# A change to a kernel

A Trainium2 kernel in raw Bass. Each change is traced through the code before it is run; then its result is given, and at the end why.

## The inputs

From the reference program:

~~~python
D_MODEL = 1024
BATCH = 1
SEQ = 1024
DEPTH = 1
DEC_BATCH = 1
DEC_SEQ = 256
PAST_LEN = 128
F32 = jnp.float32
HEAD_DIM = 64
MIX_WIDTH = D_MODEL
N_HEADS_A = MIX_WIDTH // (2 * HEAD_DIM)
WIDTH_A = N_HEADS_A * HEAD_DIM
N_HEADS_B = MIX_WIDTH // (2 * HEAD_DIM)
N_KV_B = N_HEADS_B // 4
WIDTH_B = N_HEADS_B * HEAD_DIM
KV_WIDTH_B = N_KV_B * HEAD_DIM
IN_COLS = 3 * WIDTH_A + WIDTH_B + 2 * KV_WIDTH_B
SPLITS = (WIDTH_A, 2 * WIDTH_A, 3 * WIDTH_A, 3 * WIDTH_A + WIDTH_B, 3 * WIDTH_A + WIDTH_B + KV_WIDTH_B)
DILATED_PATTERNS = ((128, 1), (512, 4), (2048, 16))
ROPE_THETA = 500000.0
ROPE_DIMS_A = HEAD_DIM // 4
AXIAL_THETA = 10000.0
GRID_W = 64
Q_BLOCK = 128
N_GROUPS = 4
EXPERTS_PER_GROUP = 8
N_EXPERTS = N_GROUPS * EXPERTS_PER_GROUP
TOP_K_IN_GROUP = 2
D_EXPERT = D_MODEL // 2
MOE_BLOCK = 128
EPS = 1e-6
NEG = -1e30
kernel_name = 'hybrid_dilated_axial_hmoe_encoder'
_drawn_inputs = setup_inputs
def setup_inputs(seed: int = 0) -> dict:
    key = jax.random.key(seed)
    ks = jax.random.split(key, 26)
    D = D_MODEL
    nrm = jax.random.normal
    return {
        'x_prompt': nrm(ks[0], (BATCH, SEQ, D), F32),
        'x_sample': nrm(ks[1], (DEC_BATCH, DEC_SEQ, D), F32),
        'c_prompt': nrm(ks[2], (BATCH, D), F32),
        'c_sample': nrm(ks[3], (DEC_BATCH, D), F32),
        'ln1_g': 1.0 + 0.05 * nrm(ks[4], (DEPTH, D), F32),
        'ln2_g': 1.0 + 0.05 * nrm(ks[5], (DEPTH, D), F32),
        'w_ada': 0.5 * D ** -0.5 * nrm(ks[6], (DEPTH, D, 6 * D), F32),
        'b_ada': 0.02 * nrm(ks[7], (DEPTH, 6 * D), F32),
        'w_in': D ** -0.5 * nrm(ks[8], (DEPTH, D, IN_COLS), F32),
        'w_out': MIX_WIDTH ** -0.5 * nrm(ks[9], (DEPTH, MIX_WIDTH, D), F32),
        'qn_g': 1.0 + 0.05 * nrm(ks[10], (DEPTH, HEAD_DIM), F32),
        'kn_g': 1.0 + 0.05 * nrm(ks[11], (DEPTH, HEAD_DIM), F32),
        'on_a_g': 1.0 + 0.05 * nrm(ks[12], (DEPTH, WIDTH_A), F32),
        'on_b_g': 1.0 + 0.05 * nrm(ks[13], (DEPTH, WIDTH_B), F32),
        'w_rg': D ** -0.5 * nrm(ks[14], (DEPTH, D, N_GROUPS), F32),
        'b_rg': 0.01 * nrm(ks[15], (DEPTH, N_GROUPS), F32),
        'w_re': D ** -0.5 * nrm(ks[16], (DEPTH, D, N_EXPERTS), F32),
        'b_re': 0.01 * nrm(ks[17], (DEPTH, N_EXPERTS), F32),
        'w1': D ** -0.5 * nrm(ks[18], (DEPTH, N_EXPERTS, D, D_EXPERT), F32),
        'w3': D ** -0.5 * nrm(ks[19], (DEPTH, N_EXPERTS, D, D_EXPERT), F32),
        'w2': D_EXPERT ** -0.5 * nrm(ks[20], (DEPTH, N_EXPERTS, D_EXPERT, D), F32),
        'lnf_g': 1.0 + 0.05 * nrm(ks[21], (D,), F32),
        'w_adaf': 0.5 * D ** -0.5 * nrm(ks[22], (D, 2 * D), F32),
        'b_adaf': 0.02 * nrm(ks[23], (2 * D,), F32),
    }
def setup_inputs(seed=0):
    import zlib
    import numpy as np
    out = dict(_drawn_inputs(seed))
    spreads = {}
    factors = {'ln1_g': 4.974,
     'ln2_g': 3.299,
     'qn_g': 8.0,
     'kn_g': 8.0,
     'on_a_g': 4.43,
     'on_b_g': 4.625,
     'b_rg': 37.895,
     'b_re': 8.0}
    for name, (base, spread) in spreads.items():
        noise = np.random.default_rng([zlib.crc32(name.encode()), seed]).standard_normal(out[name].shape)
        drawn = base * np.exp(spread * noise) if base else spread * noise
        out[name] = jnp.asarray(drawn.astype(out[name].dtype))
    for name, factor in factors.items():
        out[name] = (out[name] * factor).astype(out[name].dtype)
    return out
~~~

## The kernel

This version passes the check below. Parts that the changes do not touch are left out, as marked.

~~~python
from contextlib import ExitStack
import numpy as np
import concourse.bass as bass
from concourse import mybir
F32 = mybir.dt.float32
F32R = mybir.dt.float32r
BF16 = mybir.dt.bfloat16
I32 = mybir.dt.int32
ALU = mybir.AluOpType
ACT = mybir.ActivationFunctionType
AX = mybir.AxisListType
P = 128
D = 1024
KC = D // P
# ... lines 15 to 18 left out
HD = 64
NHA = NHB = 8
NKVB = 2
NKH = NHA + NKVB
WA = NHA * HD
IN_COLS = 3 * WA + WA + 2 * NKVB * HD
EPS = 1e-6
NG, EPG, NE, FE = 4, 8, 32, 512
HALF = 512
SCALE = HD ** -0.5
VW = HD + 1
BW = HD + 2
VA = NHA * VW
WIN = 256
NOV = (2 * T) // P - 1
NBLK = NE + NOV
NRAW, NEXTRA = 12, 8
BLOCKS = [(0, 512), (512, 1024), (1024, 1536), (1536, 2048), (2048, 2304)]
class Steps:
    def __init__(self, eng, sem):
        self.eng, self.sem, self.base, self.n = eng, sem, 0, 0
# ... lines 40 to 46 left out
        self.base, self.n = i * per + self.kept, 0
    def leave(self, times):
        assert self.n == self.per, (self.n, self.per)
        self.base, self.n = self.kept + times * self.per, 0
class Memory:
    def __init__(self, nc, ctx, prefix, retired):
        self.nc, self.ctx, self.prefix, self.owned, self.retired = nc, ctx, prefix, [], retired
        ctx.callback(self.release)
    def release(self):
        self.retired.extend(self.owned)
    def block(self):
        self.clear_retired()
        return self.ctx.enter_context(self.nc.Block())
    def clear_retired(self):
        if self.retired:
            self.nc.clear_and_free_semaphores(self.retired)
            self.retired.clear()
    def sb(self, name, shape, dt=F32):
        return self.ctx.enter_context(self.nc.sbuf_tensor(f"{self.prefix}_{name}", shape, dt))
    def ps(self, name, shape=(P, 512), dt=F32):
        return self.ctx.enter_context(self.nc.psum_tensor(f"{self.prefix}_{name}", list(shape), dt))
    def sem(self, name):
        self.owned.append(self.nc.alloc_semaphore(f"{self.prefix}_{name}"))
        return self.owned[-1]
    def sems(self, name, n):
        return [self.sem(f"{name}{i}") for i in range(n)]
def make_identity(nc, eng, ident, sem):
    eng.memset(ident[:], 0.0).then_inc(sem, 1)
# ... lines 75 to 204 stand in the diff
        ident = m.sb("ident", [P, P])
        ss, ms, rstd = m.sb("ss", [P, 2]), m.sb("ms", [P, 2]), m.sb("rstd", [P, 2])
        ss8, ms8, rs8 = m.sb("ss8", [P, 8]), m.sb("ms8", [P, 8]), m.sb("rs8", [P, 8])
        neghalf, eps = m.sb("neghalf", [P, 8]), m.sb("eps", [P, 8])
        tp = m.ps("tp", (P, D))
        pp = [m.ps(f"pp{n}") for n in range(4)]
        names = ("const_made", "ss_ready", "ms_ready", "rstd_ready", "h_mul", "h_ready", "tp_ready",
                 "hi_ready", "hT_ready", "reduced", "ms8_ready", "rs8_ready", "dve_own")
        (const_made, ss_ready, ms_ready, rstd_ready, h_mul, h_ready, tp_ready, hi_ready, hT_ready, reduced,
         ms8_ready, rs8_ready, dve_own) = (m.sem(n) for n in names)
        proj_ready, copied, squared = m.sems("proj_ready", 5), m.sems("copied", 5), m.sems("squared", 5)
# ... lines 216 to 221 left out
        SCALED = [i for i, (v, _) in enumerate(PARTS) if vectors[v][3] is not None]
        NSLOT = len(PARTS) * KC // KS
        ring = m.sb("ring", [P, NR, KS, CW])
        row, norm_w = m.sb("row", [2, 2, CW]), m.sb("norm_w", [2, CW])
        pm = [m.ps(f"pm{i}", (P, HALF)) for i in range(2)]
        PLACES = [(t, n) for t in range(NT) for n in ((3, 4, 0, 1, 2) if t == LAST else (0, 1, 2, 3, 4))]
        PLACE_OF = {place: g for g, place in enumerate(PLACES)}
        ring_loaded, bias_loaded = m.sems("ring_loaded", NR), m.sems("bias_loaded", 2)
        ring_used, scaled, norm_w_loaded, row_stored = (
# ... lines 231 to 237 stand in the diff
        def order(last):
            return (3, 4, 0, 1, 2) if last else (0, 1, 2, 3, 4)
        stores = [(q_dram, 0, WA), (k_dram, 0, WA), (v_dram, 0, VA), (q_dram, WA, WA)]
        @block.sync
        def _(sp):
            def load_x(t, b):
                sp.dma_start(x[:, b, :], x_all[bass.ts(t, P), :]).then_inc(x_loaded[b], 16)
            def load_rope(t, b):
                sp.dma_start(rope[:, b, :], rope_tab[bass.ts(t, P), :]).then_inc(rope_loaded[b], 16)
# ... lines 247 to 254 left out
            def load_bias(i):
                v, part = PARTS[i]
                _, b, c0, norm = vectors[v]
                cols = slice(c0 + part * CW, c0 + (part + 1) * CW)
                if i >= 2:
                    sp.wait_ge(row_stored, 16 * (i - 1))
                sp.dma_start(row[:, i % 2, :], b[cols].unsqueeze(0).to_broadcast([2, CW])).then_inc(bias_loaded[i % 2], 16)
                if i in SCALED:
                    if SCALED.index(i):
                        sp.wait_ge(scaled, SCALED.index(i))
                    sp.dma_start(norm_w[:], norm[part * CW:(part + 1) * CW].unsqueeze(0).to_broadcast([2, CW])).then_inc(norm_w_loaded, 16)
            def store_row(i):
                v, part = PARTS[i]
                if i in SCALED:
                    sp.wait_ge(scaled, SCALED.index(i) + 1)
# ... lines 270 to 275 stand in the diff
            load_bias(1)
            def body(t, b, u, s_next, last):
                peeled = isinstance(t, int)
                if not peeled or t + 2 < NT:
                    sp.wait_ge(h_ready, t + 1)
# ... lines 281 to 287 stand in the diff
                        load_ring(slot + 1)
                        load_ring(slot + 2)
                    if slot >= 2 and slot % 2 == 0 and slot <= NSLOT:
# ... lines 291 to 293 left out
                    if n == 4:
                        sp.wait_ge(staged[4], t + 2)
                        sp.dma_start(k_dram[bass.ts(t, P), WA:WA + 128], stage[:, 1536:1664]).then_inc(stored[4], 16)
                        sp.dma_start(v_dram[bass.ts(t, P), VA:VA + 128], stage[:, 1664:1792]).then_inc(stored[4], 16)
# ... lines 298 to 303 left out
                    rows = values[:].rearrange("p h d -> p (h d)") if n == 2 else stage[:, PLACE[n]]
                    sp.dma_start(dst[bass.ts(t, P), c:c + w], rows).then_inc(stored[n], 16)
                if not peeled or t + 2 < NT:
                    load_rope(t + 2, b)
            tiles(sp, body)
            for n in range(4):
                sp.wait_ge(stored[n], 16 * (NT + 1))
            sp.wait_ge(stored[4], 32 * (NT + 1))
# ... lines 312 to 330 stand in the diff
                    pool.tensor_tensor(ms8[:, 0:w], ss8[:, 0:w], eps[:, 0:w], ALU.add).then_inc(ms8_ready, 1)
                    pool.wait_ge(ms8_ready, 2 * t + j + 1)
                    pool.tensor_tensor(rs8[:, 0:w], ms8[:, 0:w], neghalf[:, 0:w], ALU.pow).then_inc(rs8_ready, 1)
            tiles(pool, body)
        @block.scalar
# ... lines 336 to 355 stand in the diff
                        act.copy(values[:, :, 0:HD], pp[PLACE_OF[t, n] % 4][:].rearrange("p (h d) -> p h d", d=HD)).then_inc(copied[n], 1)
                    else:
                        act.copy(stage[:, PLACE[n]], pp[PLACE_OF[t, n] % 4][:, 0:hi - lo]).then_inc(copied[n], 1)
                    if n >= 3:
                        w = (512, 128)[n - 3]
                        act.wait_ge(staged[7 - n], t + 1)
                        act.activation(sq[:, 0:w], pp[PLACE_OF[t, n] % 4][:, 0:w], ACT.Square, scale=HD ** -0.5).then_inc(squared[n], 1)
# ... lines 363 to 367 left out
            tiles(act, body)
        @block.vector
        def _(dve):
# ... lines 371 to 380 stand in the diff
                dve.tensor_tensor(hT_lo[:, b].rearrange("p k t -> p (k t)"), tp[:],
                                  hT_hi[:, b].rearrange("p k t -> p (k t)").bitcast(F32), ALU.subtract).then_inc(hT_ready, 1)
            def rope_a(t, b, u, n, last):
                v = stage[:, PLACE[n]].rearrange("p (h d) -> p h d", d=HD)
                a, c = (z[:, 0:128].rearrange("p (h d) -> p h d", d=16) for z in (t1, t1[:, 128:256]))
                cos = rope[:, b, 0:16].unsqueeze(1).to_broadcast([P, 8, 16])
                sin = rope[:, b, 16:32].unsqueeze(1).to_broadcast([P, 8, 16])
                dve.wait_ge(copied[n], t + 2)
                dve.wait_ge(staged[(4, 0)[n]], t + 1 + int(last and n == 0))
                dve.wait_ge(rope_loaded[b], (u + 1) * 16)
# ... lines 391 to 395 left out
            def norm_b(t, b, u, n, last):
# ... lines 397 to 414 left out
                for c in range(2):
                    step = dve.tensor_tensor(s5[:, :, :, c, :], v5[:, :, :, 1 - c, :],
# ... lines 417 to 420 left out
            def take_row(i):
                dve.wait_ge(ring_used, (i + 1) * KC // KS)
                dve.wait_ge(bias_loaded[i % 2], 16 * (i // 2 + 1))
                r = row[:, i % 2, :]
                dve.tensor_tensor(r, r, pm[i % 2][0:2, 0:CW], ALU.add).then_inc(group_added, 1)
                for j in range(1, KS):
                    dve.wait_ge(group_added, KS * i + j)
                    dve.tensor_copy(moved[:], pm[i % 2][32 * j:32 * j + 2, 0:CW]).then_inc(group_moved, 1)
                    dve.wait_ge(group_moved, (KS - 1) * i + j)
                    dve.tensor_tensor(r, r, moved[:], ALU.add).then_inc(group_added, 1)
                if i in SCALED:
# ... lines 432 to 443 stand in the diff
                    if n != 2:
                        (norm_b if n >= 3 else rope_a)(t, b, u, n, last)
                    elif not last:
# ... lines 447 to 449 left out
        def _(pe):
            def transposes(t):
                pe.wait_ge(h_ready, t + 1)
# ... lines 453 to 457 left out
            def modulate(i):
                if i >= NSLOT:
                    return
                part, c = divmod(i, KC // KS)
                pe.wait_ge(ring_loaded[i % NR], 16 * (i // NR + 1))
                if part >= 2 and c == 0:
                    pe.wait_ge(group_added, KS * (part - 1))
                for k in range(KS):
# ... lines 466 to 483 stand in the diff
                                           stop=(k == KC - 1 and a is hT_lo))
# ... lines 485 to 490 stand in the diff
            tiles(pe, body)
class Ahead:
    def __init__(self, m):
        self.raw, self.ident = m.sb("raw", [P, NRAW, D]), m.sb("ident", [P, P])
        self.gain = m.sb("gain", [P, KC])
        self.raw_loaded, self.w_loaded = m.sems("raw_loaded", NRAW), m.sems("w_loaded", KC)
        self.o_loaded, self.x_loaded, self.gain_loaded = m.sems("o_loaded", 2), m.sems("x_loaded", 2), m.sem("gain_loaded")
    def load_weights(self, sp, w_out, on_a_g, on_b_g, x_all):
        half = P // 2
        sp.dma_start(self.gain[0:half, :], on_a_g.rearrange("(p k) -> p k", k=KC)).then_inc(self.gain_loaded, 16)
        sp.dma_start(self.gain[half:P, :], on_b_g.rearrange("(p k) -> p k", k=KC)).then_inc(self.gain_loaded, 16)
# ... lines 502 to 508 left out
def stage_dilated(nc, retired, ahead, kT_b, kL_b, v2_b, parts_b, qT_b, ident_f, ident, fold, q_dram, k_dram, v_dram, count_tab, branches, y_dram):
# ... lines 510 to 516 left out
    with ExitStack() as ctx:
# ... lines 518 to 543 left out
        block = m.block()
# ... lines 545 to 557 left out
        def _(sp):
            def load_heads(hp):
                cols, at = slice(hp * P, (hp + 1) * P), slice(hp % 2 * P, (hp % 2 + 1) * P)
# ... lines 561 to 579 left out
            for h in range(NHA):
# ... lines 581 to 597 left out
                if 1 <= h < NHA - 1:
                    if h == 1:
                        sp.wait_ge(zeros_made, 1)
                    first, end = NE + (h - 1) * NOV // (NHA - 2), NE + h * NOV // (NHA - 2)
# ... lines 602 to 607 left out
        def _(pool):
# ... lines 609 to 612 left out
            for h in range(NHA):
                cols = slice(h % 4 * HD, (h % 4 + 1) * HD)
# ... lines 615 to 629 left out
            for kv in range(NKVB):
                step = pool.tensor_tensor(v2_b[:, :, kv, 1, :], q[:, :, kv * HD:(kv + 1) * HD], v2_b[:, :, kv, 0, :].bitcast(F32),
# ... lines 632 to 634 left out
        def _(act):
            def split_hi(h):
                cols = slice(h % 4 * HD, (h % 4 + 1) * HD)
# ... lines 638 to 640 left out
                for c in range(2):
                    step = act.copy(parts_k[:, h % 2, :, c, :], k[:, :, cols])
# ... lines 643 to 908 left out
        block = m.block()
# ... lines 910 to 918 left out
        def halves(dst, u, hh, half):
            c = NT0 // 2
            if hh is not None:
                return dst[:, u % 2, half * c:(half + 1) * c, hh, :], tp[half][:].rearrange("p (c t) -> p c t", t=P)
            return (dst[:, u % 2, 0:2, 2 * half:2 * half + 2, :], tp[half][:].rearrange("p (h c t) -> p c h t", h=2, t=P))
# ... lines 924 to 1232 left out
        w_hi, w_lo = m.sb("w_hi", [P, KC, D], F32R), m.sb("w_lo", [P, KC, D], F32R)
        ring, ring_loaded, gain, ident = ahead.raw, ahead.raw_loaded, ahead.gain, ahead.ident
        raw_loaded, o_loaded, x_loaded, gain_loaded = ahead.w_loaded, ahead.o_loaded, ahead.x_loaded, ahead.gain_loaded
# ... lines 1236 to 1240 left out
        sq, h2T = m.sb("sq", [P, D]), m.sb("h2T", [P, KC, P])
        ss, ms, rstd = m.sb("ss", [P, 1]), m.sb("ms", [P, 1]), m.sb("rstd", [P, 1])
# ... lines 1243 to 1254 left out
        block = m.block()
# ... lines 1256 to 1270 left out
            def load_mods(s):
                for dst, v in ((g1, 2), (sh2, 3), (a2, 4)):
                    sp.dma_start(dst[:], mods[s, v, :].unsqueeze(0).to_broadcast([P, D])).then_inc(mods_loaded, 16)
# ... lines 1274 to 1297 left out
        def _(pool):
            pool.memset(neghalf[:], -0.5).then_inc(consts, 1)
            pool.memset(eps[:], EPS).then_inc(consts, 1)
            pool.wait_ge(consts, 2)
            def body(t, b, u, s):
                pool.wait_ge(ss_ready, t + 1)
                pool.tensor_tensor(ms[:], ss[:], eps[:], ALU.add).then_inc(ms_ready, 1)
                pool.wait_ge(ms_ready, t + 1)
                pool.tensor_tensor(rstd[:], ms[:], neghalf[:], ALU.pow).then_inc(rstd_ready, 1)
            tiles(pool, body)
# ... lines 1308 to 1458 left out
        before = m.sb("before", [P, NT + 1, NE], BF16)
# ... lines 1460 to 1465 left out
        pp = m.ps("pp", (P, (NT + 1) * NE))
# ... lines 1467 to 1470 left out
        block = m.block()
# ... lines 1472 to 1495 left out
        def _(sp):
            for n in range(NEXTRA):
                w, k = (w2[0], FE // P) if n < NEXTRA // 2 else (w3[1], KC)
                rows = slice(n, n + 1) if n < NEXTRA // 2 else slice(2 * n - NEXTRA, 2 * n - NEXTRA + 2)
                sp.dma_start(extra[:, n, :], w.rearrange("(p k) n -> p k n", k=k)[:, rows, :].rearrange("p k n -> p (k n)")
                             ).then_inc(extra_loaded[n], 16)
        @block.scalar
        def _(act):
            act.wait_ge(subbed, 1)
            act.activation(t4[:], t4[:], ACT.Exp).then_inc(exped, 1)
            act.wait_ge(d_ready, 1)
            act.activation(v2[:], v2[:], ACT.Exp).then_inc(e_ready, 1)
# ... lines 1508 to 1595 left out
        def _(pe):
            pe.wait_ge(consts, CONSTS)
            pe.wait_ge(sel_ready, 1)
            pe.matmul(pp[:], ones[:], before[:].rearrange("p t e -> p (t e)"), start=True, stop=False, skip_group_check=True)
            pe.matmul(pp[:, 0:NT * NE], upper[:], sel[:].rearrange("p t e -> p (t e)"), start=False, stop=True,
                      skip_group_check=True).then_inc(pos_ready, 1)
            for n in range(NCH * NT):
                if n % NT == 0:
                    pe.wait_ge(places_ready, n // NT + 1)
                mm = pe.matmul(tp[:, 0:NB2], at_place[:, n, :], in_blk[:, n, :], start=(n == 0), stop=(n == NCH * NT - 1))
            mm.then_inc(tokens_ready, 1)
def stage_experts(nc, retired, xg, x_loaded, ident, raw, raw_loaded, extra, extra_loaded, tokens, overflow, h2_dram, w1, w3, w2, y_dram):
    FC = FE // P
    CH, NSPL = D, 6
    with ExitStack() as ctx:
        m = Memory(nc, ctx, "exp", retired)
        w_hi, w_lo = m.sb("w_hi", [P, NSPL, CH], F32R), m.sb("w_lo", [P, NSPL, CH], F32R)
# ... lines 1613 to 1615 left out
        hT_hi, hT_lo = m.sb("hT_hi", [P, FC, P], F32R), m.sb("hT_lo", [P, FC, P], F32R)
        y = m.sb("y", [P, D])
        pa, pb, thp = m.ps("pa"), m.ps("pb"), m.ps("thp")
        py, txp = m.ps("py", (P, D)), m.ps("txp", (P, D))
# ... lines 1620 to 1627 left out
        block = m.block()
# ... lines 1629 to 1640 left out
        def experts(eng, body, tail=None):
# ... lines 1642 to 1920 left out
def stage_combine(nc, retired, raw, ident, gates, slots, x1, y_dram, mods, out):
    NY, NM, AHEAD = 3, 3, 4
    with ExitStack() as ctx:
# ... lines 1924 to 1926 left out
        ys, sq, res = m.sb("ys", [P, NY, D + 1]), m.sb("sq", [P, D + 1]), m.sb("res", [P, 2, D])
        ms, rstd, neghalf = m.sb("ms", [P, 2]), m.sb("rstd", [P, 2]), m.sb("neghalf", [P, 1])
# ... lines 1929 to 1931 left out
        (eps_made, half_made, gate_ready, mixed, gated, x2_ready, ms_ready, rstd_ready, scaled, res_ready) = (m.sem(n) for n in names)
        y_loaded = m.sems("y_loaded", NT)
        stored, g2_loaded, last_loaded = m.sems("stored", 2), m.sems("g2_loaded", 2), m.sems("last_loaded", 2)
        block = m.block()
        def seq(t):
            return int(t >= NT0)
        def load_mods(eng, s, which):
            for dst, v in which:
                eng.dma_start(dst[:, s, :], mods[s, v, :].unsqueeze(0).to_broadcast([P, D])).then_inc(
                    (g2_loaded if dst is g2 else last_loaded)[s], 16)
        @block.sync
        def _(sp):
            def store(t):
                sp.wait_ge(res_ready, t + 1)
                sp.dma_start(out[t * P:(t + 1) * P, :], res[:, t % 2, :]).then_inc(stored[t % 2], 16)
            load_mods(sp, 0, [(g2, 5)])
            sp.wait_ge(y_loaded[0], 32)
            load_mods(sp, 0, [(af, 7), (shf, 6)])
            for t in range(NT):
                store(t)
            for b in range(2):
                sp.wait_ge(stored[b], 16 * (NT // 2))
# ... lines 1954 to 1974 left out
        def _(act):
            for t in range(NT):
                for i in range(2):
                    step = act.activation(gate[:, t, i, :], ident[:], ACT.Copy, scale=gates[:, i, t:t + 1])
                step.then_inc(gate_ready, 1)
            act.wait_ge(eps_made, 1)
            for t in range(NT):
                if t == 2:
                    load_mods(act, 1, [(g2, 5), (af, 7), (shf, 6)])
                act.wait_ge(x2_ready, t + 1)
                if t:
                    act.wait_ge(ms_ready, t)
                if t >= 2:
                    act.wait_ge(rstd_ready, t - 1)
                act.activation(sq[:], ys[:, t % NY, :], ACT.Square, scale=D ** -0.5, accum_out=ms[:, t % 2:t % 2 + 1]
                               ).then_inc(ms_ready, 1)
# ... lines 1991 to 2018 left out
        def _(pe):
            for t in range(NT):
                pe.wait_ge(gate_ready, t + 1)
                pe.wait_ge(y_loaded[t], 32)
                if t >= NM:
                    pe.wait_ge(gated, t - NM + 1)
                for c in (0, HALF):
                    for i, y in enumerate((ya, yb)):
                        mm = pe.matmul(mix[t % NM][:, c:c + HALF], gate[:, t, i, :], y[:, t, c:c + HALF], start=(i == 0), stop=(i == 1))
                mm.then_inc(mixed, 1)
def hybrid_encoder_kernel(nc, x_all, c_all, ln1_g, ln2_g, w_ada, b_ada, w_in, w_out, qn_g, kn_g, on_a_g, on_b_g,
                          w_rg, b_rg, w_re, b_re, w1, w3, w2, lnf_g, w_adaf, b_adaf, rope_tab, count_tab, out):
    def scratch(name, shape):
        return nc.dram_tensor(name, shape, F32, kind="Internal").ap()
    mods = scratch("mods", (2, 8, D))
    q, k, v = scratch("q", (T, WA + NHB * HD)), scratch("k", (T, NKH * HD)), scratch("v", (T, VA + NKVB * HD))
    branches = scratch("near", (T, NHA, BW)), scratch("far", (S0, NHA, BW))
# ... lines 2036 to 2049 stand in the diff
        kT, kL, v2 = m.sb("kT", [P, NKVB, T], F32R), m.sb("kL", [P, NKVB, T], F32R), m.sb("v2", [P, NT, NKVB, 2, HD], F32R)
        partsB, qTB = m.sb("parts", [P, NHB, 2, HD], F32R), m.sb("qT", [P, NHB // NKVB, P], F32R)
        ident_f, ident, fold = ahead.ident, m.sb("ident", [P, P], F32R), m.sb("fold", [P, HD])
        stage_dilated(nc, retired, ahead, kT, kL, v2, partsB, qTB, ident_f, ident, fold, q, k, v, count_tab, branches, y)
        stage_grouped(nc, retired, ahead, w_out, on_a_g, on_b_g, x_all, kT, kL, v2, partsB, qTB, ident_f, ident, fold, q, branches, o)
    with ExitStack() as ctx:
        m = Memory(nc, ctx, "route", retired)
# ... lines 2057 to 2060 left out
        with ExitStack() as ring_ctx:
            raw, raw_loaded = ahead.raw, ahead.raw_loaded
# ... lines 2063 to 2066 left out
            xg, x_loaded = beside.sb("xg", [P, 2, D]), beside.sems("x_loaded", 2)
# ... lines 2068 to 2086 left out
def count_table():
# ... lines 2088 to 2090 left out
    key, row = np.arange(WIN)[None, :], np.arange(P)[:, None]
# ... lines 2092 to 2119 left out
~~~

## The check

Each version is built for the chip and then run in the instruction-level simulator with its race detector on. The run must end, and the outputs must be finite and agree with the reference within bounds. A version can fail by a data race, a semaphore race, a deadlock, NaN or inf, wrong values, a read of memory that it has not written, or a refusal by the build. The simulator fills memory that was never written with NaN and refuses most reads of bytes that still belong to an earlier tile.

## Change 1, to the kernel above

~~~diff
--- before.py
+++ after.py
@@ -75,130 +75,27 @@
     eng.wait_ge(sem, 1)
     eng.affine_select(out=ident[:], in_=ident[:], compare_op=ALU.not_equal, fill=1.0, base=0,
                       pattern=[[-1, P]], channel_multiplier=1).then_inc(sem, 1)
-def stage_modulation(nc, retired, w_hi, w_lo, cT, first, x_all, c_all, w_ada, b_ada, ln1_g, w_in, rope_tab, qn_g, kn_g, mods):
-    NR = 10
-    WHALF = IN_COLS // 2
-    NV, NC, NWC = 2, 2 * KC, 2 * KC
-    ON_POOL, ROW_AT = (1, 4, 7, 10), 6
-    ON_DVE = [n for n in range(NWC) if n not in ON_POOL]
-    with ExitStack() as ctx:
-        m = Memory(nc, ctx, "mod", retired)
-        ring = m.sb("ring", [P, NR, WHALF])
-        c_sb, norm_w, row = first.sh1[0:2, :], first.a1[0:2, :], first.x[0:2]
-        ident = m.sb("ident", [2, 2])
-        pc = m.ps("pc")
-        pm = [m.ps(f"pm{i}", [2, D]) for i in range(2)]
-        names = ("c_loaded", "silued", "id_made", "cT_ready", "cT_copied", "ring_used", "hi_ready", "lo_ready", "row_ready",
-                 "scaled", "norm_w_loaded", "row_stored", "pad_made", "pool_lo")
-        (c_loaded, silued, id_made, cT_ready, cT_copied, ring_used, hi_ready, lo_ready, row_ready,
-         scaled, norm_w_loaded, row_stored, pad_made, pool_lo) = (m.sem(n) for n in names)
-        ring_loaded = m.sems("ring_loaded", NR)
-        bias_loaded = m.sems("bias_loaded", 2)
-        def split_low(eng, n, made):
-            k, half = divmod(n, 2)
-            cols = slice(half * WHALF, (half + 1) * WHALF)
-            eng.wait_ge(hi_ready, n + 1)
-            eng.tensor_tensor(w_lo[:, k, cols], ring[:, (NC + n) % NR, :], w_hi[:, k, cols].bitcast(F32), ALU.subtract).then_inc(made, 1)
-        block = m.block()
-        @block.sync
-        def _(sp):
-            sp.dma_start(c_sb[:], c_all).then_inc(c_loaded, 16)
-            for n in range(NC + NWC):
-                if n >= NR:
-                    if n - NR < NC:
-                        sp.wait_ge(ring_used, n - NR + 1)
-                    elif n - NR - NC in ON_POOL:
-                        sp.wait_ge(pool_lo, ON_POOL.index(n - NR - NC) + 1)
-                    else:
-                        sp.wait_ge(lo_ready, ON_DVE.index(n - NR - NC) + 1)
-                k, v = (n % KC, n // KC) if n < NC else divmod(n - NC, 2)
-                w, width = (w_ada, D) if n < NC else (w_in, WHALF)
-                sp.dma_start(ring[:, n % NR, 0:width], w.rearrange("(p k) n -> p k n", k=KC)[:, k, v * width:(v + 1) * width]
-                             ).then_inc(ring_loaded[n % NR], 16)
-            sp.wait_ge(row_stored, 32)
-            first.load_tiles(sp, x_all, rope_tab, qn_g, kn_g)
-            first.load_mods(sp, mods, 0)
-        @block.gpsimd
-        def _(pool):
-            for v in range(NV):
-                pool.dma_start(row[:, v, :], b_ada[v * D:(v + 1) * D].unsqueeze(0).to_broadcast([2, D])).then_inc(bias_loaded[v], 16)
-            pool.dma_start(norm_w[:], ln1_g[:].unsqueeze(0).to_broadcast([2, D])).then_inc(norm_w_loaded, 16)
-            pool.memset(ident[:], 0.0).then_inc(id_made, 1)
-            pool.wait_ge(id_made, 1)
-            pool.affine_select(out=ident[:], in_=ident[:], compare_op=ALU.not_equal, fill=1.0, base=0,
-                               pattern=[[-1, 2]], channel_multiplier=1).then_inc(id_made, 1)
-            pool.wait_ge(row_ready, 1)
-            pool.dma_start(mods[:, 0, :], row[:, 0, :]).then_inc(row_stored, 16)
-            for i, n in enumerate(ON_POOL):
-                if i == 2:
-                    pool.wait_ge(scaled, 1)
-                    pool.dma_start(mods[:, 1, :], row[:, 1, :]).then_inc(row_stored, 16)
-                split_low(pool, n, pool_lo)
-        @block.scalar
-        def _(act):
-            act.wait_ge(c_loaded, 16)
-            act.activation(c_sb[:], c_sb[:], ACT.Silu).then_inc(silued, 1)
-            for n in range(NWC):
-                k, half = divmod(n, 2)
-                i = NC + n
-                act.wait_ge(ring_loaded[i % NR], 16 * (i // NR + 1))
-                act.copy(w_hi[:, k, half * WHALF:(half + 1) * WHALF], ring[:, i % NR, :]).then_inc(hi_ready, 1)
-        @block.vector
-        def _(dve):
-            dve.memset(cT[:], 0.0).then_inc(pad_made, 1)
-            dve.wait_ge(pad_made, 1)
-            dve.wait_ge(cT_ready, 1)
-            dve.tensor_copy(cT[:, 0:2 * KC], pc[:, 0:2 * KC]).then_inc(cT_copied, 1)
-            for n in ON_DVE:
-                if n in (0, ROW_AT):
-                    v = n // ROW_AT
-                    dve.wait_ge(ring_used, (v + 1) * KC)
-                    dve.wait_ge(bias_loaded[v], 16)
-                    dve.tensor_tensor(row[:, v, :], row[:, v, :], pm[v][:], ALU.add).then_inc(row_ready, 1)
-                if n == ROW_AT:
-                    dve.wait_ge(row_ready, 2)
-                    dve.wait_ge(norm_w_loaded, 16)
-                    dve.scalar_tensor_tensor(out=row[:, 1, :], in0=row[:, 1, :], scalar=1.0, in1=norm_w[:], op0=ALU.add, op1=ALU.mult
-                                             ).then_inc(scaled, 1)
-                split_low(dve, n, lo_ready)
-        @block.tensor
-        def _(pe):
-            pe.wait_ge(silued, 1)
-            pe.wait_ge(id_made, 2)
-            for k in range(KC):
-                mm = pe.transpose(pc[:, 2 * k:2 * k + 2], c_sb[:, k:D:KC], ident[:])
-            mm.then_inc(cT_ready, 1)
-            pe.wait_ge(cT_copied, 1)
-            for n in range(NC):
-                v, k = divmod(n, KC)
-                pe.wait_ge(ring_loaded[n % NR], 16 * (n // NR + 1))
-                for j in range(D // HALF):
-                    mm = pe.matmul(pm[v][:, j * HALF:(j + 1) * HALF], cT[:, 2 * k:2 * k + 2], ring[:, n % NR, j * HALF:(j + 1) * HALF],
-                                   start=(k == 0), stop=(k == KC - 1))
-                mm.then_inc(ring_used, 1)
-class First:
-    def __init__(self, m):
-        self.x, self.rope = m.sb("x", [P, 2, D]), m.sb("rope", [P, 2, 160])
-        self.a1, self.sh1, self.gqk = m.sb("a1", [P, D]), m.sb("sh1", [P, D]), m.sb("gqk", [P, 2, HD])
-        self.x_loaded, self.rope_loaded = m.sems("x_loaded", 2), m.sems("rope_loaded", 2)
-        self.mods_loaded = m.sem("mods_loaded")
-    def load_tiles(self, sp, x_all, rope_tab, qn_g, kn_g):
-        for t in range(2):
-            sp.dma_start(self.x[:, t, :], x_all[t * P:(t + 1) * P, :]).then_inc(self.x_loaded[t], 16)
-            sp.dma_start(self.rope[:, t, :], rope_tab[t * P:(t + 1) * P, :]).then_inc(self.rope_loaded[t], 16)
-        sp.dma_start(self.gqk[:, 0, :], qn_g[:].unsqueeze(0).to_broadcast([P, HD])).then_inc(self.mods_loaded, 16)
-        sp.dma_start(self.gqk[:, 1, :], kn_g[:].unsqueeze(0).to_broadcast([P, HD])).then_inc(self.mods_loaded, 16)
-    def load_mods(self, sp, mods, s):
-        sp.dma_start(self.sh1[:], mods[s, 0, :].unsqueeze(0).to_broadcast([P, D])).then_inc(self.mods_loaded, 16)
-        sp.dma_start(self.a1[:], mods[s, 1, :].unsqueeze(0).to_broadcast([P, D])).then_inc(self.mods_loaded, 16)
-def stage_projection(nc, retired, w_hi, w_lo, cT, first, x_all, mods, rope_tab, w_ada, b_ada, w_adaf, b_adaf, ln2_g, lnf_g, q_dram, k_dram, v_dram):
+def stage_projection(nc, retired, x_all, c_all, mods, rope_tab, w_ada, b_ada, w_adaf, b_adaf, ln1_g, ln2_g, lnf_g, qn_g, kn_g, w_in,
+                     q_dram, k_dram, v_dram):
     CW, KS, NR = 256, 4, 2
+    NSLICE = 8
+    PIECES = [(n, k, 2) for n in range(4) for k in range(0, KC, 2)] + [(4, k, 4) for k in range(0, KC, 4)]
+    LOW_ON_POOL = [g for g, (n, k, _) in enumerate(PIECES) if n < 4 and k == 6]
+    LOW_ON_DVE = [g for g in range(len(PIECES)) if g not in LOW_ON_POOL]
     with ExitStack() as ctx:
         m = Memory(nc, ctx, "prj", retired)
-        x, rope, a1, sh1, gqk = first.x, first.rope, first.a1, first.sh1, first.gqk
-        x_loaded, rope_loaded, mods_loaded = first.x_loaded, first.rope_loaded, first.mods_loaded
+        with ExitStack() as plain:
+            below = Memory(nc, plain, "plain", retired)
+            plain_hi, raw = below.sb("w_hi", [P, KC, IN_COLS]), below.sb("w_lo", [P, KC, IN_COLS])
+            plain_hT, plain_hL = below.sb("hT_hi", [P, 4, HALF]), below.sb("hT_lo", [P, 2, D])
+        w_hi, w_lo = m.sb("w_hi", [P, KC, IN_COLS], F32R), m.sb("w_lo", [P, KC, IN_COLS], F32R)
+        hT_hi, hT_lo = m.sb("hT_hi", [P, 2, KC, P], F32R), m.sb("hT_lo", [P, 2, KC, P], F32R)
+        cT = m.sb("cT", [P, 2 * KC + 32])
+        x, rope = m.sb("x", [P, 2, D]), m.sb("rope", [P, 2, 160])
+        a1, sh1, gqk = m.sb("a1", [P, D]), m.sb("sh1", [P, D]), m.sb("gqk", [P, 2, HD])
+        x_loaded, rope_loaded = m.sems("x_loaded", 2), m.sems("rope_loaded", 2)
+        mods_loaded = m.sem("mods_loaded")
         h = m.sb("h", [P, D])
-        hT_hi, hT_lo = m.sb("hT_hi", [P, 2, KC, P], F32R), m.sb("hT_lo", [P, 2, KC, P], F32R)
         stage = m.sb("stage", [P, IN_COLS - WA])
         values = m.sb("values", [P, NHA, VW])
         sq, t1 = m.sb("sq", [P, 512]), m.sb("t1", [P, 512])
@@ -231,7 +128,29 @@
             m.sem(n) for n in ("ring_used", "scaled", "norm_w_loaded", "row_stored"))
         moved = m.sb("moved", [2, CW])
         group_added, group_moved = m.sem("group_added"), m.sem("group_moved")
+        gained = plain_hL[:, 1]
+        slices = [ring[:].rearrange("p r k n -> p (r k n)").rearrange("p (k n) -> p k n", n=HALF), plain_hT[:]]
+        slices += [plain_hi[:, 4 * r:4 * r + 4, HALF * at:HALF * (at + 1)] for at in (3, 1, 2) for r in range(2)]
+        bias = [plain_hi[0:1, 2 * v:2 * v + 2, 0:HALF] for v in range(2)]
+        rows1 = [plain_hi[0:1, i, 3 * HALF:4 * HALF] for i in range(4)]
+        summed = [stage[:, 0:512], stage[:, 512:1024], stage[:, 1024:1536], sq[:]]
+        spread, other = t1[:, 0:P], t1[:, P:P + 1]
+        pair, c_sb = m.sb("pair", [1, 32]), sh1[0:2, :]
+        names = ("c_loaded", "silued", "pad_made", "cT_ready", "cT_copied", "spread_made", "pair_made", "first_bias", "gain_loaded",
+                 "slice_used", "summed_kept", "spread_ready", "sh1_kept", "gained_ready", "first_mul", "other_ready", "other_kept", "other_stored",
+                 "a1_made", "w_hi_ready", "w_lo_dve", "w_lo_pool")
+        (c_loaded, silued, pad_made, cT_ready, cT_copied, spread_made, pair_made, first_bias, gain_loaded,
+         slice_used, summed_kept, spread_ready, sh1_kept, gained_ready, first_mul, other_ready, other_kept, other_stored,
+         a1_made, w_hi_ready, w_lo_dve, w_lo_pool) = (m.sem(n) for n in names)
+        slice_loaded, w_loaded = m.sems("slice_loaded", NSLICE), m.sems("w_loaded", len(PIECES))
         block = m.block()
+        def piece(g):
+            n, k, w = PIECES[g]
+            return slice(k, k + w), slice(*BLOCKS[n])
+        def split_low(eng, g, made):
+            ks, cols = piece(g)
+            eng.wait_ge(w_hi_ready, g + 1)
+            eng.tensor_tensor(w_lo[:, ks, cols], raw[:, ks, cols], w_hi[:, ks, cols].bitcast(F32), ALU.subtract).then_inc(made, 1)
         def tiles(eng, body):
             for t in range(NT):
                 body(t, t % 2, t // 2, int(t + 1 >= NT0), t == LAST)
@@ -270,6 +189,25 @@
                 else:
                     sp.wait_ge(group_added, KS * (i + 1))
                 sp.dma_start(mods[:, 2 + v, part * CW:(part + 1) * CW], row[:, i % 2, :]).then_inc(row_stored, 16)
+            sp.dma_start(c_sb, c_all).then_inc(c_loaded, 16)
+            w_vec = w_ada.rearrange("(p k) n -> p k n", k=KC)
+            for i in range(NSLICE):
+                v, r = divmod(i, 2)
+                sp.dma_start(slices[i], w_vec[:, 4 * r:4 * r + 4, v * HALF:(v + 1) * HALF]).then_inc(slice_loaded[i], 16)
+                if i == 1:
+                    load_x(0, 0)
+                    load_rope(0, 0)
+                    sp.dma_start(a1[:], ln1_g[:].unsqueeze(0).to_broadcast([P, D])).then_inc(gain_loaded, 16)
+            w_proj = w_in.rearrange("(p k) n -> p k n", k=KC)
+            for g in range(len(PIECES)):
+                ks, cols = piece(g)
+                sp.dma_start(raw[:, ks, cols], w_proj[:, ks, cols]).then_inc(w_loaded[g], 16)
+                if g == 7:
+                    load_x(1, 1)
+                    load_rope(1, 1)
+                    sp.dma_start(gqk[:, 0, :], qn_g[:].unsqueeze(0).to_broadcast([P, HD])).then_inc(mods_loaded, 16)
+                    sp.dma_start(gqk[:, 1, :], kn_g[:].unsqueeze(0).to_broadcast([P, HD])).then_inc(mods_loaded, 16)
+            sp.wait_ge(slice_used, 1)
             for i in range(NR):
                 load_ring(i)
             load_bias(0)
@@ -281,7 +219,9 @@
                     load_x(t + 2, b)
                 if peeled and t == NT0 - 2:
                     sp.wait_ge(h_ready, NT0)
-                    first.load_mods(sp, mods, 1)
+                    sp.wait_ge(other_stored, 64)
+                    sp.dma_start(sh1[:], mods[1, 0, :].unsqueeze(0).to_broadcast([P, D])).then_inc(mods_loaded, 16)
+                    sp.dma_start(a1[:], mods[1, 1, :].unsqueeze(0).to_broadcast([P, D])).then_inc(mods_loaded, 16)
                 for n in order(last):
                     slot = PLACE_OF[t, n]
                     if slot % 2 and slot + 2 < NSLOT:
@@ -312,19 +252,39 @@
             sp.wait_ge(row_stored, 16 * len(PARTS))
         @block.gpsimd
         def _(pool):
+            for v in range(2):
+                pool.dma_start(bias[v], b_ada[v * D:(v + 1) * D].rearrange("(o k n) -> o k n", o=1, n=HALF)).then_inc(first_bias, 16)
             pool.memset(neghalf[:], -0.5)
             pool.memset(eps[:], EPS)
             pool.memset(values[:], 1.0)
             make_identity(nc, pool, ident, const_made)
+            pool.memset(pair[:], 0.0).then_inc(pair_made, 1)
+            pool.wait_ge(pair_made, 1)
+            pool.memset(pair[0:1, 0:2], 1.0).then_inc(pair_made, 1)
+            pool.memset(t1[:, 0:P + 1], 0.0).then_inc(spread_made, 1)
+            for j in range(KS):
+                pool.wait_ge(spread_made, 2 * j + 1)
+                pool.affine_select(out=spread, in_=spread, compare_op=ALU.not_equal, fill=1.0, base=-32 * j,
+                                   pattern=[[0, P]], channel_multiplier=1).then_inc(spread_made, 1)
+                pool.affine_select(out=other, in_=other, compare_op=ALU.not_equal, fill=1.0, base=-32 * j - 1,
+                                   pattern=[[0, 1]], channel_multiplier=1).then_inc(spread_made, 1)
             def rstd_of(t, b):
                 pool.wait_ge(ss_ready, t + 1)
                 pool.tensor_tensor(ms[:, b:b + 1], ss[:, b:b + 1], eps[:, 0:1], ALU.add).then_inc(ms_ready, 1)
                 pool.wait_ge(ms_ready, t + 1)
                 pool.tensor_tensor(rstd[:, b:b + 1], ms[:, b:b + 1], neghalf[:, 0:1], ALU.pow).then_inc(rstd_ready, 1)
             rstd_of(0, 0)
+            split_low(pool, LOW_ON_POOL[0], w_lo_pool)
+            pool.wait_ge(other_kept, 4)
+            for i in range(4):
+                v, half = divmod(i, 2)
+                pool.dma_start(mods[1:2, v, half * HALF:(half + 1) * HALF], rows1[i]).then_inc(other_stored, 16)
             def body(t, b, u, s_next, last):
                 if not last:
                     rstd_of(t + 1, 1 - b)
+                if t == 0:
+                    for g in LOW_ON_POOL[1:]:
+                        split_low(pool, g, w_lo_pool)
                 for j in range(2):
                     w = (8, NKVB)[j]
                     pool.wait_ge(reduced, 2 * t + j + 1)
@@ -336,20 +296,50 @@
         def _(act):
             def square(t, b, u):
                 act.wait_ge(x_loaded[b], (u + 1) * 16)
-                if not isinstance(t, int) or t:
+                if t:
                     act.wait_ge(tp_ready, t)
                 act.activation(h[:], x[:, b, :], ACT.Square, scale=D ** -0.5, accum_out=ss[:, b:b + 1]).then_inc(ss_ready, 1)
             def split_hi(t, b):
                 act.wait_ge(tp_ready, t + 1)
                 act.copy(hT_hi[:, b].rearrange("p k t -> p (k t)")[:, 0:HALF], tp[:, 0:HALF])
                 act.copy(hT_hi[:, b].rearrange("p k t -> p (k t)")[:, HALF:D], tp[:, HALF:D]).then_inc(hi_ready, 1)
+            def split_w(g):
+                n, _, _ = PIECES[g]
+                ks, cols = piece(g)
+                act.wait_ge(w_loaded[g], 16)
+                act.wait_ge(slice_used, (1, 6, 8, 4, 1)[n])
+                if n == 3:
+                    act.wait_ge(other_stored, 64)
+                act.copy(w_hi[:, ks, cols], raw[:, ks, cols]).then_inc(w_hi_ready, 1)
+            def keep_sum(i):
+                act.wait_ge(slice_used, 2 * i + 2)
+                act.copy(summed[i], pp[i][:]).then_inc(summed_kept, 1)
+            def keep_shift(half):
+                act.wait_ge(spread_ready, half + 1)
+                act.copy(sh1[:, half * HALF:(half + 1) * HALF], pm[half][:]).then_inc(sh1_kept, 1)
+            act.wait_ge(c_loaded, 16)
+            act.activation(c_sb, c_sb, ACT.Silu).then_inc(silued, 1)
             square(0, 0, 0)
+            keep_sum(0)
+            act.wait_ge(cT_ready, 1)
+            keep_sum(1)
+            keep_shift(0)
+            keep_shift(1)
+            keep_sum(2)
+            keep_sum(3)
+            for g in range(3):
+                split_w(g)
             split_hi(0, 0)
+            split_w(3)
             def body(t, b, u, s_next, last):
                 if not last:
                     square(t + 1, 1 - b, u + b)
                 for n in order(last):
                     lo, hi = BLOCKS[n]
+                    if t == 0:
+                        for g, (block_of, _, _) in enumerate(PIECES):
+                            if block_of == n + 1:
+                                split_w(g)
                     act.wait_ge(proj_ready[n], t + 1)
                     act.wait_ge(stored[n], (t + 1) * (16 if n < 4 else 32))
                     if n == 2:
@@ -371,10 +361,12 @@
             own = Steps(dve, dve_own)
             def make_h(t, b, u, s):
                 dve.wait_ge(rstd_ready, t + 1)
-                dve.wait_ge(mods_loaded, 64 + 32 * s)
+                dve.wait_ge(a1_made, 2)
+                if s:
+                    dve.wait_ge(mods_loaded, 64)
                 dve.scalar_tensor_tensor(out=h[:], in0=x[:, b, :], scalar=rstd[:, b:b + 1], in1=a1[:], op0=ALU.mult,
                                          op1=ALU.mult).then_inc(h_mul, 1)
-                dve.wait_ge(h_mul, t + 1)
+                dve.wait_ge(h_mul, t)
                 dve.tensor_tensor(h[:], h[:], sh1[:], ALU.add).then_inc(h_ready, 1)
             def split_lo(t, b):
                 dve.wait_ge(hi_ready, t + 1)
@@ -432,12 +424,52 @@
                     dve.wait_ge(group_added, KS * (i + 1))
                     dve.wait_ge(norm_w_loaded, 16 * (SCALED.index(i) + 1))
                     dve.scalar_tensor_tensor(out=r, in0=r, scalar=1.0, in1=norm_w[:], op0=ALU.add, op1=ALU.mult).then_inc(scaled, 1)
-            make_h(0, 0, 0, 0)
+            def halves(z):
+                return [z[:, i * HALF:(i + 1) * HALF] for i in range(2)]
+            dve.memset(cT[:], 0.0).then_inc(pad_made, 1)
+            dve.wait_ge(pad_made, 1)
+            dve.wait_ge(cT_ready, 1)
+            dve.tensor_copy(cT[:, 0:2 * KC], pm[0][:, 0:2 * KC]).then_inc(cT_copied, 1)
+            dve.wait_ge(rstd_ready, 1)
+            dve.wait_ge(gain_loaded, 16)
+            dve.scalar_tensor_tensor(out=gained, in0=x[:, 0, :], scalar=rstd[:, 0:1], in1=a1[:], op0=ALU.mult, op1=ALU.mult
+                                     ).then_inc(gained_ready, 1)
+            dve.wait_ge(slice_used, 3)
+            for half in range(2):
+                dve.wait_ge(other_ready, half + 1)
+                dve.tensor_copy(rows1[half], pp[half][0:1, :]).then_inc(other_kept, 1)
+            dve.wait_ge(gained_ready, 1)
+            dve.wait_ge(ss_ready, 1)
+            for half in range(2):
+                to = halves(h[:])[half]
+                dve.wait_ge(spread_ready, 3 + half)
+                dve.scalar_tensor_tensor(out=to, in0=pm[half][:], scalar=1.0, in1=halves(gained)[half], op0=ALU.add, op1=ALU.mult
+                                         ).then_inc(first_mul, 1)
+                dve.wait_ge(first_mul, half + 1)
+                dve.wait_ge(sh1_kept, half + 1)
+                step = dve.tensor_tensor(to, to, halves(sh1[:])[half], ALU.add)
+            step.then_inc(h_ready, 1)
+            for g in LOW_ON_DVE[:2]:
+                split_low(dve, g, w_lo_dve)
             split_lo(0, 0)
+            split_low(dve, LOW_ON_DVE[2], w_lo_dve)
+            for half in range(2):
+                dve.wait_ge(other_ready, 3 + half)
+                dve.scalar_tensor_tensor(out=rows1[2 + half], in0=pp[2 + half][0:1, :], scalar=1.0, in1=halves(a1[0:1])[half],
+                                         op0=ALU.add, op1=ALU.mult).then_inc(other_kept, 1)
+            dve.wait_ge(other_kept, 4)
+            for half in range(2):
+                g = halves(a1[:])[half]
+                dve.scalar_tensor_tensor(out=g, in0=pm[half][:], scalar=1.0, in1=g, op0=ALU.add, op1=ALU.mult).then_inc(a1_made, 1)
+            dve.wait_ge(mods_loaded, 32)
             def body(t, b, u, s_next, last):
                 if not last:
                     make_h(t + 1, 1 - b, u + b, s_next)
                 for n in order(last):
+                    if t == 0:
+                        for g in LOW_ON_DVE:
+                            if PIECES[g][0] == n + 1:
+                                split_low(dve, g, w_lo_dve)
                     slot = PLACE_OF[t, n]
                     if slot and slot % 2 == 0 and slot <= NSLOT:
                         take_row(slot // 2 - 1)
@@ -466,18 +498,70 @@
                     j = 2 * (c * KS + k)
                     mm = pe.matmul(pm[part % 2][32 * k:32 * k + 32, 0:CW], cT[:, j:j + 32], ring[:, i % NR, k, :], start=(c == 0), stop=(c == 1))
                 mm.then_inc(ring_used, 1)
+            def vector_slice(i):
+                v, r = divmod(i, 2)
+                pe.wait_ge(slice_loaded[i], 16)
+                for j in range(KS):
+                    k = 4 * r + j
+                    mm = pe.matmul(pp[v][32 * j:32 * j + 32, :], cT[:, 2 * k:2 * k + 32], slices[i][:, j, :],
+                                   start=(r == 0 and j > 0), stop=(r == 1))
+                mm.then_inc(slice_used, 1)
+            def spread_vector(i):
+                pe.wait_ge(summed_kept, i + 1)
+                if i < 2:
+                    pe.wait_ge(cT_copied, 1)
+                else:
+                    pe.wait_ge(sh1_kept, i - 1)
+                pe.matmul(pm[i % 2][:], spread, summed[i], start=True, stop=True).then_inc(spread_ready, 1)
+            def other_vector(i):
+                pe.matmul(pp[i][0:1, :], other, summed[i], start=True, stop=True).then_inc(other_ready, 1)
             pe.wait_ge(const_made, 2)
+            pe.wait_ge(silued, 1)
+            for k in range(KC):
+                mm = pe.transpose(pm[0][:, 2 * k:2 * k + 2], c_sb[:, k:D:KC], ident[0:2, 0:2])
+            mm.then_inc(cT_ready, 1)
+            pe.wait_ge(pair_made, 2)
+            pe.wait_ge(first_bias, 32)
+            for i in range(4):
+                pe.matmul(pp[i][0:32, :], pair[:], bias[i // 2][:, i % 2, :], start=True, stop=False)
+            pe.wait_ge(cT_copied, 1)
+            pe.wait_ge(spread_made, 2 * KS + 1)
+            vector_slice(0)
+            vector_slice(1)
+            vector_slice(2)
+            vector_slice(3)
+            spread_vector(0)
+            spread_vector(1)
+            other_vector(0)
+            other_vector(1)
+            vector_slice(4)
+            vector_slice(5)
+            vector_slice(6)
+            spread_vector(2)
+            vector_slice(7)
+            spread_vector(3)
             transposes(0)
+            other_vector(2)
+            other_vector(3)
             for n in range(5):
                 pe.sem_inc(bank_read[n], 1)
+            at = {(n, k): g for g, (n, k, _) in enumerate(PIECES)}
             def body(t, b, u, s_next, last):
                 pe.wait_ge(hT_ready, t + 1)
                 for n in order(last):
                     lo, hi = BLOCKS[n]
+                    if t == 0 and n < 4:
+                        pe.wait_ge(other_kept, n + 1)
                     if PLACE_OF[t, n] >= 4:
                         t0, n0 = PLACES[PLACE_OF[t, n] - 4]
                         pe.wait_ge(bank_read[n0], t0 + 2)
                     for k in range(KC):
+                        if t == 0 and (n, k) in at:
+                            g = at[n, k]
+                            if g in LOW_ON_POOL:
+                                pe.wait_ge(w_lo_pool, LOW_ON_POOL.index(g) + 1)
+                            else:
+                                pe.wait_ge(w_lo_dve, LOW_ON_DVE.index(g) + 1)
                         for a, w in ((hT_hi, w_hi), (hT_hi, w_lo), (hT_lo, w_hi)):
                             mm = pe.matmul(pp[PLACE_OF[t, n] % 4][:, 0:hi - lo], a[:, b, k, :], w[:, k, lo:hi],
                                            start=(k == 0 and w is w_hi and a is hT_hi),
@@ -485,6 +569,8 @@
                     mm.then_inc(proj_ready[n], 1)
                     if n == 2 and not last:
                         transposes(t + 1)
+                    if PLACE_OF[t, n] == 1:
+                        pe.wait_ge(a1_made, 2)
                     if PLACE_OF[t, n] % 2:
                         modulate(PLACE_OF[t, n] - 1)
                         modulate(PLACE_OF[t, n])
@@ -2036,14 +2122,10 @@
     o, h2 = scratch("o", (T, D)), scratch("h2", (T, D))
     y = scratch("y", (NBLK * P, D))
     retired = []
-    with ExitStack() as ctx:
-        m = Memory(nc, ctx, "in", retired)
-        w_hi, w_lo = m.sb("w_hi", [P, KC, IN_COLS], F32R), m.sb("w_lo", [P, KC, IN_COLS], F32R)
-        cT, first = m.sb("cT", [P, 2 * KC + 32]), First(m)
-        stage_modulation(nc, retired, w_hi, w_lo, cT, first, x_all, c_all, w_ada, b_ada, ln1_g, w_in, rope_tab, qn_g, kn_g, mods)
-        stage_projection(nc, retired, w_hi, w_lo, cT, first, x_all, mods, rope_tab, w_ada, b_ada, w_adaf, b_adaf, ln2_g, lnf_g, q, k, v)
+    stage_projection(nc, retired, x_all, c_all, mods, rope_tab, w_ada, b_ada, w_adaf, b_adaf, ln1_g, ln2_g, lnf_g, qn_g, kn_g, w_in, q, k, v)
     late = ExitStack()
     held = Memory(nc, late, "ahead", retired)
+    held.clear_retired()
     ahead = Ahead(held)
     with ExitStack() as ctx:
         m = Memory(nc, ctx, "kv", retired)
~~~

### Trace

1. Hunks in order.
 - Hunk 1: `stage_modulation` and `First` go. `plain_hi`, `raw`, `plain_hT`, `plain_hL` are float32 tensors released before `w_hi`, `w_lo`, `hT_hi`, `hT_lo` are allocated. `PIECES` has 18 entries.
 - Hunk 2: `slices`, `bias`, `rows1`, `summed`, `spread`, `other`, `pair`, and 22 named semaphores plus 8 and 18.
 - Hunks 3 and 4, sync: loads of c, slices, x, gain and w_in; row 1 of mods reloads a1 and sh1.
 - Hunk 5, gpsimd: bias loads, `pair`, `spread`, four low splits, four stores to mods.
 - Hunk 6, scalar: `split_w`, `keep_sum`, `keep_shift`.
 - Hunks 7 and 8, vector: `make_h` waits, first h, `rows1`, a1, splits.
 - Hunks 9 and 10, tensor: slices, spreads, `a1_made` wait.
 - Hunk 11: one stage call and `held.clear_retired()`.

2. Aliases. `[P,8,2304]` twice, `[P,4,512]` against `[P,2,8,128]` (2048 elements each) and `[P,2,1024]` against the same: sizes match pairwise in order, so released space is retaken at the same places. Each float32 name is written and read under its own name; matmuls later read only bytes written as float32r by copies or subtractions.

3. Space. Per partition: w 147456, hT 16384, cT 192, x 8192, rope 1280, a1 and sh1 8192, gqk 512, h 4096, stage 7168, values 2080, sq and t1 4096, ident 512, small statistics 24 + 96 + 64, ring 8192, row 2048, norm_w 1024, moved 1024. Sum 212632. `pair` adds 128: 212760 against about 208 KiB. If the three 8-byte tensors pad to 32 bytes, it is 212832. Lines 216 to 221 are left out, so the total cannot be shown exactly. PSUM: tp 2, pp 4, pm 2, eight banks.

4. Vector arithmetic. `c_sb[:, k:D:KC]` transposed gives element 8p+k, matching `"(p k) n"`. `cT[:, 2k:2k+32]` ends at 46 of 48, padding zeroed after `pad_made`. Output rows 0 and 1 of each quadrant are the two sequences; the others are finite. Slice 0 is v=0, k 0..3; slice 1 is v=0, k 4..7; slice 7 is v=3, k 4..7. Is `start=(r == 0 and j > 0)` wrong for j=0? The bias matmul `start=True, stop=False` opens `pp[i][0:32]`, full 512 columns, so j=0 must add. Quadrants 1 to 3 start themselves; the Trainium skill's PSUM page says bits are cleared per bank and written quadrant. `pair` is 1 in columns 0 and 1, so both rows get the bias once. Correct.

5. `spread` has ones in rows 0, 32, 64, 96 (`base=-32 * j`), `other` in rows 1, 33, 65, 97. Increments: 1 + 8 = 9, and the tensor engine waits `2 * KS + 1` = 9; the loop waits 1, 3, 5, 7. All 128 rows of `summed` are written, so zero weights meet finite values.

6. PSUM reuse. pm[0]: transposes, then the DVE copy (`cT_copied`), spread 0, `keep_shift(0)`, spread 2 after `sh1_kept` 1. pm[1] the same with 2. DVE reads both at `spread_ready` 3 and 4, again for a1; `modulate` is first reached at place 1 behind `pe.wait_ge(a1_made, 2)`. pp[i] is copied at `slice_used` 2i+2, overwritten by `other_vector(i)` after `summed_kept`, read by DVE, and projection n waits `other_kept` n+1. Does a ScalarE read meet a write in one bank? `keep_sum(1)` reads pp[1]; `spread_vector(1)` waits it before `other_vector(1)`. Closed.

7. SBUF overlaps with w_hi. Slices 2,3 use columns 1536:2048, 4,5 use 512:1024, 6,7 use 1024:1536; the split waits `(1, 6, 8, 4, 1)[n]` for blocks 0..4 match. Block 0 holds bias, read before slice 0's increment. Block 3 also holds `rows1`, closed by `other_stored` 64 from four stores. `rows1` over slice 2: DVE waits `slice_used` 3. `raw` is overwritten by `split_low` only after `w_hi_ready` g+1, which follows the ScalarE read and the load.

8. Other overlaps. `slices[1]` over hT_hi: `split_hi(0)` needs `tp_ready` 1, after slice 7 on the tensor queue. `gained` is hT_lo buffer 1, next written by the t=1 split, behind h_ready and later transposes. Ring: sync waits `slice_used` 1. `summed` in stage and sq, `spread` in t1: first overwriters need `proj_ready[0]`, issued after every spread and other matmul; matmuls complete in program order. `c_sb` in sh1: `cT_ready` precedes `keep_shift`. x buffer 0 is reloaded after h_ready 1, which follows `gained_ready`.

9. Counts. `h_mul` now starts at t=1, and `wait_ge(h_mul, t)` agrees. `mods_loaded`: 32 for gqk, 64 after row 1; DVE waits 32, then 64 where s is 1. Reload waits h_ready NT0 and `other_stored` 64. a1 is updated only after `other_kept` 4, so `a1[0:1]` is read as the plain gain. h is (1+scale)·x·rstd·gain + shift, the same function as before.

10. Prologue deadlock? ScalarE: silu, square, sum 0, sum 1, shifts, sum 2, sum 3. Tensor: slices 0..3, spreads 0 and 1 (need sums 0, 1), others 0 and 1, slices 4..6, spread 2 (sum 2 needs 6, available), slice 7, spread 3, transposes(0), others 2 and 3. DVE gets others 0 and 1 before `spread_ready` 3. Its splits 0 and 1 need `split_w(0..1)`, `split_lo` needs `split_hi(0)`, all after sum 3 with no back wait. Pool's piece 3 needs `split_w(3)`, after `split_hi`. Its stores need DVE's fourth `other_kept`, behind others 3 and 4 only.

11. Body t=0. Pool list is 3, 7, 11, 15. ScalarE issues 4..7 at n=0, 8..11 at n=1, 12..15 at n=2, 16..17 at n=3. Piece 15 holds pool before `reduced`, and needs ScalarE at n=2; that point requires projections 0 and 1, needing pool pieces 3 and 7 and DVE pieces 4..6. DVE's `make_h(1)` needs rstd 2, which pool computes before its splits of pieces 7, 11 and 15. Squares for n=3 come later. DVE pieces 8..10 at n=1 need only ScalarE's n=1 start; `take_row(0)` at slot 2 needs modulate at place 1, behind `a1_made`, already complete. No cycle. The last tile's order leaves t=0 untouched.

12. Legality: `scalar_tensor_tensor` has at most one PSUM input each time; Pool never touches PSUM; matmuls in the prologue pair float32 with float32. `held.clear_retired()` clears the finished stage's semaphores before `Ahead` allocates, between blocks, like `block()`. With the new ones, semaphores total about a hundred live.

13. Weighing: no fault follows from the printed lines. Remaining doubts are the 128 bytes of `pair` and the builder's handling of reused space. The riskiest access is the `w_hi` block 3 write over `rows1`, closed by `act.wait_ge(other_stored, 64)`. A pass is forecast.

Verdict before the run: it passes the check (chance of passing: 82 in 100).

### Result

The version failed with a semaphore race.

~~~text
SemaphoreRace: SP (I-3616) increments semaphore 153:dil_k_loaded0 from 0 to 16 but is not ordered after Pool (I-3612), which cleared it: on hardware the increment may land before that and be discarded.
~~~

## Trying a fix

Pool instruction I-3612 cleared semaphore 153, and SP's I-3616 raises it from 0 to 16 under its new owner's name, `dil_k_loaded0`, with no order between the two. The `held.clear_retired()` added before `ahead = Ahead(held)` set this off. It clears and frees the projection stage's semaphores before `Ahead` and `stage_dilated` allocate, so their numbers are reused at once, and the dilated `m.block()` likely finds `retired` empty. Where `block()` does the clearing, its own stage has already allocated, so a freed number serves only after that block has ended. A repair must put every engine behind Pool's clear before reuse. Dropping the early clear would keep the projection's enlarged semaphore set live beside `Ahead` and the dilated stage, likely too many. A small block keeps the early release.

~~~diff
--- before.py
+++ after.py
@@ -2126,5 +2126,15 @@
     late = ExitStack()
     held = Memory(nc, late, "ahead", retired)
-    held.clear_retired()
+    with ExitStack() as ctx:
+        m = Memory(nc, ctx, "settle", retired)
+        cleared = m.sem("cleared")
+        block = m.block()
+        @block.gpsimd
+        def _(pool):
+            pool.sem_inc(cleared, 1)
+        for engine_of in (block.sync, block.scalar, block.vector, block.tensor):
+            @engine_of
+            def _(eng):
+                eng.wait_ge(cleared, 1)
     ahead = Ahead(held)
     with ExitStack() as ctx:
~~~

`cleared` is allocated before the clear, so it takes no number being cleared. Pool raises it after the clear in program order, and the other four engines wait for it before any reuse. The new block allocates no memory and holds one extra semaphore, which the dilated `block()` later clears in the usual pattern. Remaining risks are that one more number does not fit beside the projection's semaphores, or that a fault in a later stage was hidden. A pass is likely. Chance of passing: 80 in 100.

The patched version passed the check.

The pass confirms that ordering the early clear before reuse ends the reported race; the patched version was not run on a chip. It cures the fault and gives up none of the change, but adds one block at which four engines wait for Pool. "A repair must put every engine behind Pool's clear" is too strong: only an engine that uses a reused number has to come after its clear, and keeping the numbers taken until the dilated `block()` would avoid this reuse altogether. "Likely too many" guessed at left-out allocations, and whether the block alone suffices was not run.

## Why change 1 failed

The deciding rule comes from the message: an increment of a reused semaphore must be ordered after its clear. Before the change, old numbers stayed taken until the dilated `block()`, after that stage's allocations. Those allocations are in left-out lines, so their place before `block()` is inferred from the stages that are printed. A chip could be harmed: the Trainium skill's overview says engines run in parallel and synchronize only through semaphores. A late clear would discard increments, and a wait for them would stay unmet.

The trace in hindsight. Step 12 went wrong: `held.clear_retired()` "clears the finished stage's semaphores before `Ahead` allocates, between blocks, like `block()`". It assumed that standing between blocks orders Pool's clear before SP's next instruction, and that the order of allocation did not matter. In `stage_modulation` and `stage_combine`, `m.sem` and `m.sems` come before `block = m.block()`, so the two calls are not alike. Step 13's "no fault follows from the printed lines" rests on this.

The same step's "about a hundred live" did not ask why an early free was wanted, though the stage had just gained 22, 8 and 18 semaphores.

Step 10 also says the Pool stores stand "behind others 3 and 4 only". The vector queue has three `split_low` calls and `split_lo(0, 0)` ahead of the last two `other_kept` increments, so the stores depend on those too. No cycle results, and the patched version ran to the end.

To carry over. When a change moves the clearing and freeing of semaphores ahead of the next stage's allocations, check which new semaphore can take a freed number, and whether something orders each of its increments after the clear.
